# A change to a kernel

A Trainium2 kernel in raw Bass. Each change is traced through the code before it is run; then its result is given, and at the end why.

## The inputs

From the reference program:

~~~python
D_MODEL = 1024
BATCH = 1
SEQ = 1024
DEPTH = 1
HEAD_DIM = 64
FOX_HEADS = 8
FOX_WIDTH = FOX_HEADS * HEAD_DIM
MLSTM_HEADS = 8
MLSTM_QK_DIM = 32
MLSTM_V_DIM = 64
MLSTM_QK_WIDTH = MLSTM_HEADS * MLSTM_QK_DIM
MLSTM_V_WIDTH = MLSTM_HEADS * MLSTM_V_DIM
MIX_WIDTH = FOX_WIDTH + MLSTM_V_WIDTH
CONV_WIDTH = 4
FOX_BLOCK = 128
MLSTM_CHUNK = 64
SPLIT_WIDTHS = (FOX_WIDTH, FOX_WIDTH, FOX_WIDTH, FOX_HEADS,
                MLSTM_QK_WIDTH, MLSTM_QK_WIDTH, MLSTM_V_WIDTH,
                MLSTM_HEADS, MLSTM_HEADS, MLSTM_V_WIDTH)
IN_PROJ_WIDTH = sum(SPLIT_WIDTHS)
N_EXPERTS = 32
TOP_K = 4
D_EXPERT = D_MODEL
SWIGLU_ALPHA = 1.702
SWIGLU_LIMIT = 7.0
MOE_BLOCK = 128
NORM_EPS = 1e-5
kernel_name = "hymba_fox_mlstm_moe_layer"
_drawn_inputs = setup_inputs
def setup_inputs(seed: int = 0) -> dict:
    key = jax.random.key(seed)
    ks = jax.random.split(key, 20)
    n = jax.random.normal
    L = DEPTH
    return {
        "x": n(ks[0], (BATCH, SEQ, D_MODEL), jnp.float32),
        "attn_norm_w": 1.0 + 0.02 * n(ks[1], (L, D_MODEL), jnp.float32),
        "w_in": n(ks[2], (L, D_MODEL, IN_PROJ_WIDTH), jnp.float32) * D_MODEL ** -0.5,
        "fox_f_bias": 3.0 + 0.5 * n(ks[3], (L, FOX_HEADS), jnp.float32),
        "fox_q_norm_w": 1.0 + 0.02 * n(ks[4], (L, HEAD_DIM), jnp.float32),
        "fox_k_norm_w": 1.0 + 0.02 * n(ks[5], (L, HEAD_DIM), jnp.float32),
        "fox_out_norm_w": 1.0 + 0.02 * n(ks[6], (L, FOX_WIDTH), jnp.float32),
        "mlstm_conv_w": 0.5 * n(ks[7], (L, CONV_WIDTH, 2 * MLSTM_QK_WIDTH), jnp.float32),
        "mlstm_i_bias": 0.1 * n(ks[8], (L, MLSTM_HEADS), jnp.float32),
        "mlstm_f_bias": 3.0 + 0.5 * n(ks[9], (L, MLSTM_HEADS), jnp.float32),
        "mlstm_out_norm_w": 1.0 + 0.02 * n(ks[10], (L, MLSTM_V_WIDTH), jnp.float32),
        "w_out": n(ks[11], (L, MIX_WIDTH, D_MODEL), jnp.float32) * MIX_WIDTH ** -0.5,
        "moe_norm_w": 1.0 + 0.02 * n(ks[12], (L, D_MODEL), jnp.float32),
        "router_w": n(ks[13], (L, D_MODEL, N_EXPERTS), jnp.float32) * D_MODEL ** -0.5,
        "router_b": 0.01 * n(ks[14], (L, N_EXPERTS), jnp.float32),
        "expert_w_gate_up": n(ks[15], (L, N_EXPERTS, D_MODEL, 2 * D_EXPERT), jnp.float32) * D_MODEL ** -0.5,
        "expert_b_gate_up": 0.01 * n(ks[16], (L, N_EXPERTS, 2 * D_EXPERT), jnp.float32),
        "expert_w_down": n(ks[17], (L, N_EXPERTS, D_EXPERT, D_MODEL), jnp.float32) * D_EXPERT ** -0.5,
        "expert_b_down": 0.01 * n(ks[18], (L, N_EXPERTS, D_MODEL), jnp.float32),
    }
def setup_inputs(seed=0):
    import zlib
    import numpy as np
    out = dict(_drawn_inputs(seed))
    spreads = {}
    factors = {'mlstm_i_bias': 8.0, 'expert_b_gate_up': 8.0, 'expert_b_down': 8.0}
    for name, (base, spread) in spreads.items():
        noise = np.random.default_rng([zlib.crc32(name.encode()), seed]).standard_normal(out[name].shape)
        drawn = base * np.exp(spread * noise) if base else spread * noise
        out[name] = __import__('jax').numpy.asarray(drawn.astype(out[name].dtype))
    for name, factor in factors.items():
        out[name] = (out[name] * factor).astype(out[name].dtype)
    return out
~~~

## The kernel

This version passes the check below. Parts that the changes do not touch are left out, as marked.

~~~python
import math
import concourse.bass as bass
from concourse import mybir
P = 128
D = 1024
S = 1024
TT = S // P
KT = D // P
H = 8
HD = 64
QK = 32
AUG = HD + 2
# ... lines 13 to 16 left out
CH = 512
# ... lines 18 to 30 left out
def layer_kernel(nc, A, out):
# ... lines 32 to 35 left out
    KB = 1024
    A_X = base
# ... lines 38 to 43 left out
        def take(self, name, shape, dt=f32):
            n = 4
            for d in shape[1:]:
                n *= d
            t = nc.alloc_sbuf_tensor_at(name, shape, dt, offset=self.at)
            self.at += (n + 63) // 64 * 64
            assert self.at <= self.end, name
            return t
# ... lines 52 to 69 left out
    before = ext.take("before", [P, P])
# ... lines 71 to 79 left out
    xin = Region(A_W + 48 * KB, 32 * KB).take("xin", [P, TT, D])
# ... lines 81 to 96 left out
    sqr = r1s.take("sqr", [P, D])
# ... lines 98 to 101 left out
    wb1 = r1c.take("wb1", [P, D])
# ... lines 103 to 138 left out
    ps = [bank_pairs[i // 2][:, (i % 2) * CH:(i % 2 + 1) * CH] for i in range(8)]
# ... lines 140 to 146 left out
    dH2 = dram("dH2", [S, D])
# ... lines 148 to 191 left out
    def hi_of(act, t, s_done, s_hi, to):
        act.wait_ge(s_done, t + 1)
        for g in range(2):
            ins = act.activation(to[:, 4 * g:4 * g + 4, tok(t)], ps[2 * (t % 2) + g][:].rearrange("p (k c) -> p k c", k=4), ACT.Copy)
# ... lines 196 to 230 left out
    def stage12():
# ... lines 232 to 234 left out
        s_ss, s_rstd, s_xn, s_tp, s_hi, s_hT = (sem("s1_" + n) for n in ("ss", "rstd", "xn", "tp", "hi", "hT"))
# ... lines 236 to 250 left out
        s_mb, s_exin, s_ex = s2("mb"), s2("exin"), s2("ex")
# ... lines 252 to 264 left out
        with nc.Block() as block:
# ... lines 266 to 386 left out
            def _(pool):
# ... lines 388 to 406 left out
                for t in range(TT):
                    pool.wait_ge(s_ss, t + 1)
                    r = rmsA[:, t:t + 1]
                    inv_root(pool, link, r, r, D).then_inc(s_rstd, 1)
# ... lines 411 to 433 left out
                def weigh_keys(t):
                    pool.wait_ge(s_ktok, t + 1)
                    if t == 0:
                        pool.wait_ge(s_ex, 1)
# ... lines 438 to 441 left out
                def exponents(t):
# ... lines 443 to 456 left out
                def piece(t, s):
                    if t is None:
                        if s == -2:
                            exponents(0)
                        return
                    if s == 5 and t + 1 < TT:
                        exponents(t + 1)
# ... lines 464 to 478 left out
            def _(act):
                link = chain(act, "s1_act")
                def split_hi(n, q):
# ... lines 482 to 487 left out
                    act.activation(WH1[:, 2 * q:2 * q + 2], RW[:, 2 * q:2 * q + 2], ACT.Copy).then_inc(s_whi, 1)
                def squares_in(t):
                    act.wait_ge(s_x[t], 16)
                    if t >= 1:
                        act.wait_ge(s_ss, t)
                    act.activation(sqr[:], xin[:, t], ACT.Square, accum_out=rmsA[:, t:t + 1]).then_inc(s_ss, 1)
# ... lines 494 to 504 left out
                def spread(t):
# ... lines 506 to 509 left out
                    for h in range(H):
                        rows = slice(32 * (h % 4), 32 * (h % 4) + 32)
                        last = act.activation(QZ[rows, h], QKT[rows, h // 4, tok(t)], ACT.Copy)
                    last.then_inc(s_qz, 1)
                def piece(t, s):
                    if t is None:
                        if s == -2:
                            act.wait_ge(s_exin, 1)
                            act.activation(ex[:], ex[:], ACT.Exp).then_inc(s_ex, 1)
                            spread(0)
                        return
                    if s == 1 and t < TT:
# ... lines 522 to 524 left out
                        act.activation(KTOK[:, t % 2].rearrange("p (g c) -> p g c", g=2), pair(1, 2 * CH).rearrange("p (g c) -> p g c", g=2)[:, :, CH - P:CH], ACT.Copy).then_inc(s_ktok, 1)
# ... lines 526 to 548 left out
                act.activation(GH[:], graw[:], ACT.Copy).then_inc(s_ghi, 1)
                for j in range(TT):
# ... lines 551 to 553 left out
                    evict(("mv", j), ACT.Copy)
# ... lines 555 to 558 left out
                for j in range(TT):
# ... lines 560 to 566 left out
                    act.activation(U[:, j // 2, 3 + (j % 2) * CH:3 + (j % 2 + 1) * CH], ps[4 + o % RING][:], ACT.Copy).then_inc(s_free["act"], 1)
# ... lines 568 to 570 left out
                act.activation(cneg[0:H], R[0:H], ACT.Copy, scale=-1.0).then_inc(s_cn, 1)
                for b in range(2):
                    act.wait_ge(s_tr, b + 1)
                    act.activation(TR[:, 4 * b:4 * b + 4, :].rearrange("p t c -> p (t c)"), ps[b][:], ACT.Copy).then_inc(s_e, 1)
                sigmoid(2)
                sigmoid(3)
                def rounded(x):
# ... lines 578 to 584 left out
                    act.activation(parts[:, :, 0 if x[0] == "k" else 1], stage[:, STAGE_OF[x] % SR], ACT.Copy).then_inc(s_hq, 1)
                def keys_out(t):
                    for g in range(2):
                        o = OUT_OF["kt", (t, g)]
                        act.wait_ge(s_out, o + 1)
                        act.activation(KB_[:, 4 * g:4 * g + 4, tok(t)], ps[4 + o % RING][:].rearrange("p (h c) -> p h c", h=4), ACT.Copy).then_inc(s_free["act"], 1)
                for u in range(NL):
# ... lines 592 to 608 left out
                    else:
                        if early_keys(u) is not None:
                            keys_out(early_keys(u))
                        evict((kind, j), ACT.Sigmoid if kind == "mo" else ACT.Copy)
# ... lines 613 to 615 left out
            def _(dve):
# ... lines 617 to 634 left out
                def from_before(t):
                    dve.wait_ge(s_int, t + 1)
                    if t == 0:
                        dve.wait_ge(s_ex, 1)
# ... lines 639 to 963 left out
    TURNS.append(("out", NHEAD - 1))
    TURN_OF = {x: n for n, x in enumerate(TURNS)}
    BY_ACT = {x: n for n, x in enumerate(x for x in TURNS if x[0] != "out")}
    s_wr = [[nc.alloc_semaphore(f"s4_raw{c}{q}") for q in range(4)] for c in range(2)]
    def load_out_weights(sp):
        for c in range(2):
            for q in range(4):
                sp.dma_start(WRAW[c][:, 2 * q:2 * q + 2], w_out[:, 2 * q:2 * q + 2, c * CH:(c + 1) * CH]).then_inc(s_wr[c][q], 16)
    def vin(t):
        return qks[t % 4 // 2][:, 0, 4 * (t % 2):4 * (t % 2) + 4].rearrange("p h a d -> p (h a d)")
    r4 = Region(A_RAW + 32 * KB, 16 * KB)
    wb4 = r4.take("wb4", [P, D])
    xr = r4.take("xr", [P, 2, D])
    h2T = r4.take("h2T", [P, KT, P])
    r4x = Region(A_X, 52 * KB)
    WRAW = [r4x.take("WRAW0", [P, KT, CH])]
    XT = r4x.take("XT", [P, 2, 2, KT, P], f32r)
    WRAW.append(r4x.take("WRAW1", [P, KT, CH]))
    sqr4 = r4x.take("sqr4", [P, D])
    XB = 4
    x1 = Region(A_X + 32 * KB, 16 * KB).take("x1", [P, XB, D])
    idxall = ext.take("idxall", [P, SBMAX + 2, 2], u32)
    tab = ext.take("tab", [1, SSB + 1, 3], i32)
    nblk = ext.take("nblk", [1, 1], i32)
    expert = ext.take("expert", [P, SSB + 1])
    rowkey = ext.take("rowkey", [P, 2])
    E1 = ext.at
# ... lines 991 to 997 stand in the diff
    logits = r4e.take("logits", [P, TT, NE])
    NUM = SBMAX + 4
    r5 = Region(A_X + 52 * KB, 12 * KB)
    m8 = r5.take("m8", [P, TT, 8])
    e4 = r5.take("e4", [P, 2, TOPK])
    negm = r5.take("negm", [P, TT])
    zsum = r5.take("zsum", [P, TT])
    G3 = r5.take("G3", [P, 3, NE], f32r)
    ix8 = r5.take("ix8", [P, TT, 8], u32)
    ixf = r5.take("ixf", [P, TT * TOPK])
    iotaE = r5.take("iotaE", [P, NE])
    iotaR = r5.take("iotaR", [P, UN])
    iotaU = r5.take("iotaU", [P, NUM])
    tokid = r5.take("tokid", [P, TT])
    srow = r5.take("srow", [P, 1])
    onesR = r5.take("onesR", [P, P], f32r)
    beforeR = r5.take("beforeR", [P, P], f32r)
    selS = r5.take("selS", [P, TT, NE], f32r)
    selF = r5.take("selF", [P, TT, NE])
    posf = r5.take("posf", [P, TT * TOPK])
    posu = r5.take("posu", [P, TT * TOPK])
    posr = r5.take("posr", [P, TT * TOPK])
    nb = r5.take("nb", [P, NE])
    be = r5.take("be", [P, NE])
    bs = r5.take("bs", [P, NE])
    le = r5.take("le", [P, NE])
    ns = r5.take("ns", [P, NE])
# ... lines 1025 to 1060 left out
    xg = Region(ext.at + 8 * KB, 8 * KB).take("xg", [P, 2, D])
# ... lines 1062 to 1075 left out
    s_hi, s_w = nc.alloc_semaphore("s6_hi"), nc.alloc_semaphore("s6_w")
    s_sc = nc.alloc_semaphore("s6_rows_back")
    s_ic, s_xg = nc.alloc_semaphore("s6_ic"), [nc.alloc_semaphore(f"s6_xg{h}") for h in range(2)]
    def load_half(sp, c, e, hf):
        for g in range(2):
            ks = slice(hf * HK + 2 * g, hf * HK + 2 * g + 2)
            if c < GU:
                at = (c % 2) * D + (c // 2) * CH
# ... lines 1084 to 1090 left out
    def bias_of(c):
        return b_gu[:, (c % 2) * D + (c // 2) * CH:(c % 2) * D + (c // 2 + 1) * CH]
    def bias_rows(rows, j):
        return rows[:, j * CH:(j + 1) * CH]
    def split_hi(act, i, hf):
        ks = slice(hf * HK, (hf + 1) * HK)
        act.activation(VH[:, i, ks], RAW[:, i, ks], ACT.Copy).then_inc(s_hi, 1)
# ... lines 1098 to 1120 left out
    def token_part(part, h):
        t = T2[:, :, part[h]]
        return t if h == 0 else t.rearrange("p (a j) c -> p a j c", a=2)
    def tokens_hi(act, h, count):
        act.wait_ge(s_xT, count)
        act.activation(token_part(HI, h), turned_rows(h), ACT.Copy).then_inc(s_xhi, 1)
    def tokens_lo(dve, h, count):
        dve.wait_ge(s_xhi, count)
        dve.tensor_tensor(token_part(LO, h), turned_rows(h), token_part(HI, h).bitcast(f32), ALU.subtract).then_inc(s_x, 1)
    def stage3():
        def s3(n):
            return sem("s3_" + n)
        s_ld, s_vl = [[s3(f"ld{i}{b}") for b in range(2)] for i in range(2)], [s3(f"vl{b}") for b in range(4)]
        s_one = s3("one")
        s_fw, s_aug, s_const, s_hots, s_vt = (s3(n) for n in ("outw", "aug", "const", "hots", "vt"))
        s_T, s_ta, s_ka, s_qa = s3("T"), s3("turn_act"), s3("ka"), s3("qa")
        s_mx, s_nmax, s_mcol, s_S, s_P, s_pv = s3("mx"), s3("nmax"), s3("mcol"), s3("S"), s3("P"), s3("pv")
        s_whi = s3("whi")
        s_first = s3("first_queries")
        s_oe, s_o, s_sq, s_fsum, s_mix = s3("oe"), s3("o"), s3("sq"), s3("fsum"), s3("mix")
        def s4(n):
            return sem("s4_" + n)
        held.extend([*s_wr[0], *s_wr[1]])
        s_wb, s_rw, s_xr, s_st = s4("wb"), s4("rw"), [s4("x0"), s4("x1")], [s4("st0"), s4("st1")]
        s_sh = [s4("sh0"), s4("sh1")]
        s_whi1, s_wlo, s_pr, s_x1, s_ss, s_rs, s_h2, s_rT, s_h2T, s_l, s_lg = (s4(n) for n in ("hi", "w", "product", "x1d", "ss", "rs", "h2", "T", "h2T", "l", "lg"))
        s_M, s_mhi, s_mlo, s_rww = s4("M"), s4("mhi"), s4("mlo"), s4("rww")
        def s5(n):
# ... lines 1149 to 1155 stand in the diff
        s_wlo0 = s4("w0")
        s_ic0 = s5("first_rows")
        def on_sync(sp):
            def tile(t):
                for i, src in ((1, dQ), (0, dK)):
                    if i == 0 and t < EARLY:
                        continue
                    if i == 0 and t == EARLY:
                        sp.wait_ge(s_vt, TT)
                    if t >= 5:
                        sp.wait_ge(s_T, TURN_OF["prep", t - 2, 2 * i + 1 if t >= EARLY + 2 else 3] + 1)
                    sp.dma_start(qks[t % 2][:, i].rearrange("p h a d -> p (h a d)"), src[tok(t), :]).then_inc(s_ld[i][t % 2], 16)
            tile(3)
            tile(4)
            sp.dma_start(KA[CROW:CROW + 2, :, CH:S].bitcast(f32), dC[:, :, CH:S]).then_inc(s_aug, 16)
            sp.wait_ge(s_hots, 1)
            for h in range(H):
                sp.dma_start(KA[MROW:STK, h].bitcast(f32).rearrange("p (r c) -> p r c", c=P), bc(hots[MROW:STK, h].unsqueeze(1), [2 * H, TT, P])).then_inc(s_aug, 16)
            for t in range(TT):
                if t >= 4:
                    sp.wait_ge(s_vt, t - 3)
                sp.dma_start(vin(t), dV[tok(t), :]).then_inc(s_vl[t % 4], 16)
            sp.dma_start(fw[:], A["fox_out_norm_w"][0].partition_broadcast(P)).then_inc(s_fw, 16)
            for t in range(5, TT):
                tile(t)
            sp.wait_ge(s_S, UNIT_OF[1, H // 2, 0])
            load_out_weights(sp)
            sp.wait_ge(s_vt, TT)
            sp.wait_ge(s_T, TURN_OF["prep", TT - 1, 3] + 1)
            sp.dma_start(wb4[:], A["moe_norm_w"][0].partition_broadcast(P)).then_inc(s_wb, 16)
            sp.dma_start(xr[:, 0], x2[tok(0), :]).then_inc(s_xr[0], 16)
            sp.wait_ge(s_pv, NU)
            sp.wait_ge(s_T, TURN_OF["out", NHEAD - 1] + 1)
            sp.dma_start(rw[:], A["router_w"][0].rearrange("(k p) e -> p k e", p=P)).then_inc(s_rw, 16)
            sp.dma_start(wbT[:], A["moe_norm_w"][0].rearrange("(k p) -> p k", p=P), allow_slow_non_contiguous=True).then_inc(s_rw, 16)
            sp.dma_start(rb[:], A["router_b"][0].partition_broadcast(P)).then_inc(s_rw, 16)
# ... lines 1192 to 1198 stand in the diff
                    if t >= 2:
                        sp.wait_ge(s_x1, 2 * (t - 1))
                    sp.dma_start(xr[:, t % 2], x2[tok(t), :]).then_inc(s_xr[t % 2], 16)
                if t == 0:
                    for g in range(4):
                        for j in range(2):
                            sp.dma_start(bias_rows(braw[32 * g:32 * g + NE], j), bias_of(j + 2 * (g // 2))).then_inc(s_braw, 16)
                if t == TT - 1:
                    sp.wait_ge(s_M, TT)
                    load(sp, 0, 0)
                    load(sp, 1, 0)
                if t >= 1:
                    sp.wait_ge(s_h2, t)
                    sp.dma_start(dH2[tok(t - 1), :], h2[:, (t - 1) % 2]).then_inc(s_sh[(t - 1) % 2], 16)
                if t >= 3:
                    finished(t - 3)
            sp.wait_ge(s_l, TT)
            load(sp, 2, 0)
            finished(TT - 2)
            finished(TT - 1)
            sp.wait_ge(s_w, 2)
            load(sp, 3, 0)
            for i in range(2):
                sp.wait_ge(s_st[i], 16 * HT)
                sp.wait_ge(s_sh[i], 16 * HT)
        def on_gpsimd(pool):
            link = chain(pool, "s3_pool")
            pool.tensor_copy(causR[:], causal[:])
# ... lines 1227 to 1231 left out
            pool.sem_inc(s_hots, 1)
# ... lines 1233 to 1261 left out
                if n is not None:
                    squares(n)
                    if n >= 1:
                        finish(n - 1)
            finish(NHEAD - 2)
            squares(NHEAD - 1)
            finish(NHEAD - 1)
            pool.wait_ge(s_pv, NU)
            pool.wait_ge(s_S, NU)
            pool.wait_ge(s_T, TURN_OF["out", NHEAD - 1] + 1)
            pool.iota(iotaE[:], pattern=[[1, NE]], base=0, channel_multiplier=0, allow_small_or_imprecise_dtypes=True)
            pool.iota(iotaR[:], pattern=[[1, UN]], base=0, channel_multiplier=0, allow_small_or_imprecise_dtypes=True)
            pool.iota(iotaU[:], pattern=[[1, NUM]], base=0, channel_multiplier=0, allow_small_or_imprecise_dtypes=True)
            pool.iota(srow[:], pattern=[[1, 1]], base=0, channel_multiplier=1, allow_small_or_imprecise_dtypes=True)
            pool.iota(tokid[:], pattern=[[P, TT]], base=-S, channel_multiplier=1, allow_small_or_imprecise_dtypes=True).then_inc(s_it, 1)
            pool.tensor_copy(onesR[:], ones[:])
            pool.tensor_copy(beforeR[:], before[:]).then_inc(s_on, 1)
            pool.memset(absent[:, 0:1], float(S))
            pool.memset(absent[:, 1:2], float(2 * S))
            pool.memset(absent[:, 2:3], float(2 * S + 1)).then_inc(s_ixz, 1)
            pool.wait_ge(s_wb, 16)
            def gates(u):
                pool.wait_ge(s_sel, u + 1)
                pool.wait_ge(s_zr, u + 1)
                link(pool.tensor_scalar(G[:, u], G[:, u], zsum[:, u:u + 1], None, ALU.mult))
                link(pool.tensor_tensor(G[:, u], G[:, u], selF[:, u], ALU.mult))
                if u >= 1:
                    pool.wait_ge(s_gT, u)
# ... lines 1290 to 1301 stand in the diff
                link(inv_root(pool, link, r, r, D))
# ... lines 1303 to 1309 stand in the diff
                link(pool.tensor_scalar(h2[:, t % 2], x1[:, t % XB], r, None, ALU.mult))
# ... lines 1311 to 1321 stand in the diff
            pool.tensor_copy(icur[:, 0:1], idxall[:, 0, 0:1]).then_inc(s_ic0, 1)
            pool.wait_ge(s_ic0, 1)
            gather(pool, 0)
            pool.wait_ge(s_ix, 4)
            pool.tensor_copy(icur[:, 1:2], idxall[:, 0, 1:2]).then_inc(s_ic, 1)
            pool.wait_ge(s_ic, 1)
            gather(pool, 1)
            for i in range(2):
                pool.wait_ge(s_st[i], 16 * HT)
            for j in range(2):
                pool.dma_start(dG[:, j * NE:(j + 1) * NE].rearrange("(t p) e -> p t e", p=P), G[:]).then_inc(s_sc, 16)
        def on_scalar(act):
            def prepared(t, i):
                n = TURN_OF["prep", t, i]
                act.wait_ge(s_T, n + 1)
                g = i % 2
                src = ps[6 + n % 2][:].rearrange("p (h c) -> p h c", h=4)
                if i < 2:
                    act.activation(KB_[:, 4 * g:4 * g + 4, tok(t)], src, ACT.Copy).then_inc(s_ta, 1)
                    return
                if t < 4:
                    act.activation(QA[0:HD, t // 4, 4 * g:4 * g + 4, tok(t % 4)], src[HD:P], ACT.Copy).then_inc(s_first, 1)
                act.activation(QB[:, t // 4, 4 * g:4 * g + 4, tok(t % 4)], src, ACT.Copy).then_inc(s_ta, 1)
            def rows(r):
                n = TURN_OF["rows", r]
                act.wait_ge(s_T, n + 1)
                heads = slice(0, H) if r < 4 else slice(HALF * (r // 8), HALF * (r // 8) + HALF)
                act.activation(QA[CROW:STK, min(r // 4, 1), heads, tok(r % 4)], bc(ps[6 + n % 2][CROW:STK, 0:P].unsqueeze(1), [STK - CROW, heads.stop - heads.start, P]), ACT.Copy).then_inc(s_ta, 1)
# ... lines 1350 to 1356 left out
            def out_of(n):
# ... lines 1358 to 1360 left out
                act.activation(OE[0:VA, n % 2], ps[4 + n % 2][0:VA], ACT.Copy).then_inc(s_oe, 1)
# ... lines 1362 to 1372 left out
            for u in range(NU):
# ... lines 1374 to 1382 left out
                if q is not None:
                    act.wait_ge(s_wr[0][q], 16)
                    act.activation(WH[:, 0, 2 * q:2 * q + 2], WRAW[0][:, 2 * q:2 * q + 2], ACT.Copy).then_inc(s_whi, 1)
            out_of(NHEAD - 1)
            def mixed_hi(t):
                act.wait_ge(s_M, t + 1)
                if t >= 2:
                    act.wait_ge(s_pr, 2 * (t - 1))
                act.activation(XT[:, t % 2, 0].rearrange("p k c -> p (k c)"), pair(1 if t == 0 else 3, D), ACT.Copy).then_inc(s_mhi, 1)
            act.wait_ge(s_S, NU)
            mixed_hi(0)
            for q in range(4):
                act.wait_ge(s_wr[1][q], 16)
                act.activation(WH[:, 1, 2 * q:2 * q + 2], WRAW[1][:, 2 * q:2 * q + 2], ACT.Copy).then_inc(s_whi1, 1)
            def turned_out(t, g):
                act.wait_ge(s_rT, 2 * t + g + 1)
                if t >= 1:
                    act.wait_ge(s_l, t)
                act.activation(h2T[:, 4 * g:4 * g + 4].rearrange("p k c -> p (k c)"), ps[4 + g], ACT.Copy).then_inc(s_h2T, 1)
            def squares_of(t):
                act.wait_ge(s_x1, 2 * t + 2)
                if t >= 1:
                    act.wait_ge(s_ss, t)
                act.activation(sqr4[:], x1[:, t % XB], ACT.Square, accum_out=rmsB[:, t:t + 1]).then_inc(s_ss, 1)
            def exponents(u):
                act.wait_ge(s_sel, u + 1)
                act.activation(e4[:, u % 2], m8[:, u, 0:TOPK], ACT.Exp, bias=negm[:, u:u + 1], accum_out=zsum[:, u:u + 1])
                act.activation(G[:, u], logits[:, u], ACT.Exp, bias=negm[:, u:u + 1]).then_inc(s_ex, 1)
# ... lines 1411 to 1428 stand in the diff
                    turned_out(t - 1, 0)
                    turned_out(t - 1, 1)
                if t >= 2:
                    gates_kept(t - 2)
                if t == 1:
                    act.wait_ge(s_bd, 48)
                    act.activation(bd3[0:3 * NE], bdr[0:3 * NE], ACT.Copy).then_inc(s_bhi, 1)
                if t == 2:
                    act.wait_ge(s_bt, 1)
                    act.wait_ge(s_mix, NHEAD)
                    act.activation(btab[:], braw[:], ACT.Copy).then_inc(s_bt, 1)
                if t == TT - 1:
                    for hf in range(2):
                        act.wait_ge(s_raw[0][hf], 32)
                        split_hi(act, 0, hf)
# ... lines 1444 to 1451 stand in the diff
                split_hi(act, c, hf)
            act.wait_ge(s_pr, 2 * TT)
            split_first(1, 0)
            act.wait_ge(s_bT, 1)
            exponents(TT - 1)
            act.wait_ge(s_ex, TT)
# ... lines 1458 to 1469 stand in the diff
                    act.wait_ge(s_list, t - 1)
                act.activation(tokR[:, t % 2], oneR[:, t % 2], ACT.Copy, scale=tokid[:, t:t + 1]).then_inc(s_tok_r, 1)
            act.wait_ge(s_ixz, 1)
            act.wait_ge(s_list, TT)
            act.activation(idxall[0:UN, :, 0], ps[7][0:UN, 0:SBMAX + 2], ACT.Identity, bias=absent[0:UN, 0:1]).then_inc(s_ix, 1)
            act.activation(idxall[UN:P, :, 0], ps[7][0:UN, 1:SBMAX + 3], ACT.Identity, bias=absent[0:UN, 0:1]).then_inc(s_ix, 1)
            act.activation(idxall[0:UN, :, 1], ps[7][0:UN, 2:SBMAX + 4], ACT.Identity, scale=2.0, bias=absent[0:UN, 1:2]).then_inc(s_ix, 1)
            act.activation(idxall[UN:P, :, 1], ps[7][0:UN, 2:SBMAX + 4], ACT.Identity, scale=2.0, bias=absent[0:UN, 2:3]).then_inc(s_ix, 1)
            for i in range(2):
                act.wait_ge(s_st[i], 16 * HT)
            split_first(2, 0)
            split_first(2, 1)
            for h in range(2):
                tokens_hi(act, h, h + 1)
        def on_vector(dve):
            link = chain(dve, "s3_dve")
            def queries(t, i):
                g = i % 2
                dve.wait_ge(s_ta, BY_ACT["prep", t, i] + 1)
                dve.tensor_copy(QA[0:HD, t // 4, 4 * g:4 * g + 4, tok(t % 4)], QB[HD:P, t // 4, 4 * g:4 * g + 4, tok(t % 4)]).then_inc(s_qa, 1)
            def biggest_of_group(g):
                t, h, n = GROUPS[g]
                dve.wait_ge(s_mx, g + 1)
                if t >= 2 and h == 0:
                    dve.wait_ge(s_mcol, t - 1)
                dve.tensor_reduce(nmax[:, t % 2, h:h + n], group_view(g), X, ALU.max, negate=True).then_inc(s_nmax, 1)
                if h + n == H:
# ... lines 1497 to 1543 left out
                    outputs(n)
                if turned_after(u - 2) is not None:
                    sums(turned_after(u - 2))
                q = split_after(u)
                if q is not None:
                    dve.wait_ge(s_whi, q + 1)
                    dve.tensor_tensor(WL[:, 0, 2 * q:2 * q + 2], WRAW[0][:, 2 * q:2 * q + 2], WH[:, 0, 2 * q:2 * q + 2].bitcast(f32), ALU.subtract).then_inc(s_wlo0, 1)
            def mixed_lo(t):
                dve.wait_ge(s_mhi, t + 1)
                dve.tensor_tensor(XT[:, t % 2, 1].rearrange("p k c -> p (k c)"), pair(1 if t == 0 else 3, D), XT[:, t % 2, 0].bitcast(f32).rearrange("p k c -> p (k c)"), ALU.subtract).then_inc(s_mlo, 1)
            def route(t):
                dve.wait_ge(s_l, t + 1)
                dve.wait_ge(s_rs, t + 1)
                dve.scalar_tensor_tensor(out=logits[:, t], in0=ps[4][:, 0:NE], scalar=rmsB[:, t:t + 1], in1=rb[:], op0=ALU.mult, op1=ALU.add).then_inc(s_lg, 1)
                dve.wait_ge(s_lg, t + 1)
                link(dve.max(m8[:, t], logits[:, t]))
                dve.tensor_scalar(negm[:, t:t + 1], m8[:, t, 0:1], -1.0, None, ALU.mult)
                link(dve.max_index(ix8[:, t], m8[:, t], logits[:, t]))
                ks = slice(t * TOPK, (t + 1) * TOPK)
                link(dve.tensor_copy(ixf[:, ks], ix8[:, t, 0:TOPK]))
                link(dve.tensor_tensor(sel[:, ks], bc(iotaE[:].unsqueeze(1), [P, TOPK, NE]), bc(ixf[:, ks].unsqueeze(2), [P, TOPK, NE]), ALU.is_equal))
                link(dve.tensor_reduce(selF[:, t], sel[:, ks].rearrange("p k e -> p e k"), X, ALU.add))
                dve.tensor_copy(selS[:, t], selF[:, t]).then_inc(s_sel, 1)
            def residual(t, c):
                dve.wait_ge(s_pr, 2 * t + c + 1)
                if c == 0:
                    dve.wait_ge(s_xr[t % 2], 16 * (t // 2 + 1))
                if c == 0 and t >= XB:
# ... lines 1572 to 1577 stand in the diff
            outputs(NHEAD - 1)
            mixed_lo(0)
            sums(NHEAD - 1)
            for q in range(4):
                dve.wait_ge(s_whi1, q + 1)
                ks = slice(2 * q, 2 * q + 2)
                dve.tensor_tensor(WL[:, 1, ks], WRAW[1][:, ks], WH[:, 1, ks].bitcast(f32), ALU.subtract).then_inc(s_wlo, 1)
            dve.wait_ge(s_mix, NHEAD)
            dve.wait_ge(s_rw, 48)
            dve.wait_ge(s_wb, 16)
            dve.wait_ge(s_it, 1)
            dve.tensor_tensor(rw[:], rw[:], bc(wbT[:].unsqueeze(2), [P, KT, NE]), ALU.mult).then_inc(s_rww, 1)
            dve.memset(onesE[:], 1.0)
            link(dve.memset(rowkey[:], -1.0))
            for g in range(4):
                keyed = dve.tensor_scalar(rowkey[32 * g:32 * g + NE, g // 2:g // 2 + 1], srow[32 * g:32 * g + NE], -32.0 * g, None, ALU.add)
            link(keyed)
# ... lines 1595 to 1600 stand in the diff
                residual(t, 1)
                if t == 1:
                    dve.wait_ge(s_braw, 16 * 8)
                    up = braw[:, CH:2 * CH]
                    dve.tensor_scalar(up, up, 1.0, None, ALU.add).then_inc(s_bt, 1)
                if t == 2:
                    dve.wait_ge(s_bhi, 1)
                    low = slice(2 * NE, 3 * NE)
                    dve.tensor_tensor(bd3[low], bdr[low], bd3[low].bitcast(f32), ALU.subtract).then_inc(s_blo, 1)
                if t in (3, 4):
                    dve.wait_ge(s_bt, 2)
                    at = 32 if t == 3 else 96
                    rows = slice(at, at + NE)
                    dve.tensor_tensor(btab[rows], braw[rows], btab[rows].bitcast(f32), ALU.subtract)
                if t >= 1:
                    route(t - 1)
            last = TT - 1
            dve.wait_ge(s_rs, TT)
# ... lines 1619 to 1624 stand in the diff
            dve.wait_ge(s_rank, 1)
            totals = ps[6][:, TT * NE:(TT + 1) * NE]
            link(dve.tensor_scalar(nb[:], totals, 1.0 / UN, (UN - 1.0) / (2 * UN), ALU.mult, ALU.add))
            link(dve.tensor_scalar(nb[:], nb[:], MAGIC, None, ALU.add))
            link(dve.tensor_scalar(nb[:], nb[:], -MAGIC, None, ALU.add))
            link(dve.tensor_scalar(ns[:], nb[:], 1.0 / 3.0, 1.0 / 3.0, ALU.mult, ALU.add))
            link(dve.tensor_scalar(ns[:], ns[:], MAGIC, None, ALU.add))
            link(dve.tensor_scalar(ns[:], ns[:], -MAGIC, None, ALU.add))
            link(dve.scalar_tensor_tensor(out=le[:], in0=ns[:], scalar=3.0, in1=nb[:], op0=ALU.mult, op1=ALU.subtract))
            link(dve.scalar_tensor_tensor(out=nb[:], in0=le[:], scalar=2.0, in1=nb[:], op0=ALU.is_equal, op1=ALU.add))
            link(dve.tensor_tensor_scan(be[:], onesE[:], nb[:], 0.0, ALU.mult, ALU.add))
            link(dve.tensor_tensor(bs[:], be[:], nb[:], ALU.subtract))
            link(dve.scalar_tensor_tensor(out=rank[:], in0=bc(bs[:].unsqueeze(1), [P, TT, NE]), scalar=float(UN), in1=ps[6][:, 0:TT * NE].rearrange("p (t e) -> p t e", e=NE), op0=ALU.mult, op1=ALU.add))
            link(dve.tensor_tensor(prod[:].rearrange("p (t k) e -> p t k e", k=TOPK), sel[:].rearrange("p (t k) e -> p t k e", k=TOPK), bc(rank[:].unsqueeze(2), [P, TT, TOPK, NE]), ALU.mult))
            link(dve.tensor_reduce(posf[:], prod[:], X, ALU.add))
            link(dve.tensor_scalar(posu[:], posf[:], 1.0 / UN, -(UN - 1.0) / (2 * UN), ALU.mult, ALU.add))
            link(dve.tensor_scalar(posu[:], posu[:], MAGIC, None, ALU.add))
            link(dve.tensor_scalar(posu[:], posu[:], -MAGIC, None, ALU.add))
            link(dve.scalar_tensor_tensor(out=posr[:], in0=posu[:], scalar=-float(UN), in1=posf[:], op0=ALU.mult, op1=ALU.add))
            for t in range(TT):
                ks = slice(t * TOPK, (t + 1) * TOPK)
                if t >= 2:
                    dve.wait_ge(s_tok_r, t - 1)
                dve.tensor_tensor(oneR[:, t % 2], bc(iotaR[:].unsqueeze(1), [P, TOPK, UN]), bc(posr[:, ks].unsqueeze(2), [P, TOPK, UN]), ALU.is_equal).then_inc(s_one_r, 1)
# ... lines 1649 to 1654 stand in the diff
            link(dve.tensor_scalar(le[:], se[:], srow[:, 0:1], None, ALU.is_le))
            link(dve.tensor_reduce(entf[:, 0:1], le[:], X, ALU.add))
            link(dve.tensor_scalar(entf[:, 0:1], entf[:, 0:1], float(NE - 1), None, ALU.min))
            dve.tensor_scalar(diag[:], ident[:, 0:SSB + 1], entf[:, 0:1], None, ALU.mult).then_inc(s_diag, 1)
            link(dve.tensor_scalar(hot[:], iotaE[:], entf[:, 0:1], None, ALU.is_equal))
            link(dve.tensor_tensor(ns[:], ns[:], se[:], ALU.subtract))
            link(dve.scalar_tensor_tensor(out=ns[:], in0=ns[:], scalar=3.0, in1=bs[:], op0=ALU.mult, op1=ALU.add))
            link(dve.scalar_tensor_tensor(out=ns[:], in0=srow[:, 0:1].broadcast_to([P, NE]), scalar=3.0, in1=ns[:], op0=ALU.mult, op1=ALU.add))
            link(dve.tensor_tensor(ns[:], ns[:], hot[:], ALU.mult))
            link(dve.tensor_reduce(entf[:, 1:2], ns[:], X, ALU.add))
            link(dve.tensor_tensor(hot[:], be[:], hot[:], ALU.mult))
            link(dve.tensor_reduce(entf[:, 3:4], hot[:], X, ALU.add))
            link(dve.tensor_tensor(entf[:, 2:3], entf[:, 3:4], entf[:, 1:2], ALU.subtract))
            link(dve.tensor_scalar(entf[:, 2:3], entf[:, 2:3], 2.5, None, ALU.is_gt))
            dve.tensor_scalar(entf[:, 1:2], entf[:, 1:2], float(SBMAX - 1), None, ALU.min).then_inc(s_tab, 1)
            dve.tensor_copy(nblk[:], se[0:1, NE - 1:NE]).then_inc(s_blocks, 1)
            dve.wait_ge(s_exp, 1)
            link(dve.tensor_copy(expert[:], ps[2][:, 0:SSB + 1]))
            dve.tensor_scalar(hot_e[:], bc(rowkey[:].unsqueeze(2), [P, 2, P]), expert[:, 0:1], None, ALU.is_equal)
            dve.wait_ge(s_tb, 1)
            dve.tensor_copy(tab[:].rearrange("a s j -> a j s"), ps[3][0:1, 0:3 * UN].rearrange("a (j s) -> a j s", j=3)[:, :, 0:SSB + 1]).then_inc(s_blocks, 1)
            split_lo(dve, 0, 1, 2)
            for h in range(2):
                tokens_lo(dve, h, h + 1)
        def on_tensor(pe):
            def free_turn(n):
                if n >= 2:
                    x = TURNS[n - 2]
# ... lines 1683 to 1813 left out
            def gates_turned(u):
                pe.wait_ge(s_G, u + 1)
                pe.transpose(ps[4][0:3 * NE, P:2 * P], G3[:].bitcast(f32).rearrange("p j e -> p (j e)"), ident[:]).then_inc(s_gT, 1)
            def down_bias(u, c, bank):
                if c == 0:
                    pe.wait_ge(s_gt, u + 1)
                if u == 0 and c == 0:
                    pe.wait_ge(s_blo, 1)
                pe.matmul(bank, GT[0:3 * NE], bd3[0:3 * NE, c * CH:(c + 1) * CH], start=True, stop=True).then_inc(s_gb, 1)
            def project(t, c):
                for k in range(KT):
                    if c == 0 and t >= 3 and k == 2:
                        down_bias(t - 3, 0, ps[5])
                    if c == 0 and t >= 3 and k == 6:
                        pe.wait_ge(s_yd, 2 * (t - 3) + 1)
                        down_bias(t - 3, 1, ps[5])
                    if c == 1 and t >= 2 and k == 4:
                        pe.wait_ge(s_h2T, 2 * (t - 1) + 1)
                        gates_turned(t - 2)
# ... lines 1833 to 1841 left out
            def turn(t, g):
# ... lines 1843 to 1845 left out
                if t >= 2 and g == 0:
                    pe.wait_ge(s_gt, t - 1)
                if t >= 2 and g == 1 and t < TT - 1:
                    pe.wait_ge(s_yd, 2 * (t - 1))
                for i in range(4):
                    k = 4 * g + i
                    last = pe.transpose(ps[4 + g][:, i * P:(i + 1) * P], x1[:, t % XB, k * P:(k + 1) * P], ident[:])
                last.then_inc(s_rT, 1)
            def router(t):
                if t == 0:
                    pe.wait_ge(s_rww, 1)
                if 1 <= t < TT - 1:
                    pe.wait_ge(s_gt, t)
# ... lines 1859 to 1880 left out
            for c in range(2):
                down_bias(TT - 3, c, ps[c])
# ... lines 1883 to 1885 left out
            pe.wait_ge(s_yd, 2 * (TT - 2))
# ... lines 1887 to 1899 left out
            gates_turned(TT - 2)
            for c in range(2):
                down_bias(TT - 2, c, ps[2 + c])
            gates_turned(TT - 1)
            pe.wait_ge(s_btT, 2)
            for c in range(2):
                down_bias(TT - 1, c, ps[c])
# ... lines 1907 to 1927 left out
    def stage6():
# ... lines 1929 to 1960 left out
        def on_sync(sp):
            def wait(s_, value):
                sp.wait_ge(s_, value)
                sp.sem_inc(s_waited, 1)
# ... lines 1965 to 1984 left out
        def on_gpsimd(pool):
            def wait(s_, value):
                pool.wait_ge(s_, value)
                pool.sem_inc(s_waited, 1)
# ... lines 1989 to 2053 left out
            pool.sem_inc(s_hot, 1)
            pool.sem_inc(s_ecur, 1)
# ... lines 2056 to 2059 left out
        def on_scalar(act):
            def act_hi(s, a):
                act.wait_ge(s_aT, s * G2 + (a + 1) * 4)
                act.activation(A2[:, 4 * a:4 * a + 4, HI[0]], ps[4 + a].rearrange("p (k c) -> p k c", k=4), ACT.Copy, scale=1.0 / ALPHA).then_inc(s_ahi, 4)
            def block_hi(s, i):
                act.wait_ge(s_a, s * G2 + (2 + i + 1))
                act.activation(A2[:, i, HI_ALL], qa[:, (i % 2) * HC:(i % 2) * HC + NW], ACT.Copy, scale=1.0 / ALPHA).then_inc(s_ahi, 1)
# ... lines 2067 to 2079 left out
            def narrow(s):
                begin(s)
                act.sem_inc(s_sg, G2)
                act.wait_ge(s_yl, s * 2 + 2)
                act.sem_inc(s_fo, 2)
# ... lines 2085 to 2105 left out
            def wide(s):
# ... lines 2107 to 2126 left out
                for c in range(GU, NCH):
                    act.wait_ge(s_mm, s * N4 + (4 * c + 4))
                    kept, moved = of_left(c)
                    act.activation(lo2[kept], ps[2 * (c % 2) + 1][moved], ACT.Copy).then_inc(s_fo, 1)
# ... lines 2131 to 2133 left out
        def on_vector(dve):
# ... lines 2135 to 2160 left out
            def narrow(s):
                dve.sem_inc(s_clip, G2)
                dve.wait_ge(s_yl, s * 2 + 2)
                dve.sem_inc(s_yl, 2)
                dve.sem_inc(s_half, 2)
# ... lines 2166 to 2215 left out
            dve.sem_inc(s_a, 2)
            dve.sem_inc(s_ev, 2)
            dve.sem_inc(s_act, 2)
            dve.sem_inc(s_yl, 2)
# ... lines 2220 to 2223 left out
        def on_tensor(pe):
            def next_tokens(h, s):
                pe.wait_ge(s_xg[h], s * 16 + 32)
                pe.wait_ge(s_x, s * 2 + 2)
                pe.sem_inc(s_waited, 1)
# ... lines 2229 to 2251 left out
            def narrow(s):
                begin(s)
                for c in range(NCH):
# ... lines 2255 to 2261 left out
                    if c < GU:
                        biased = bias_in(o, c)
                        if c == GU - 1:
                            biased.then_inc(s_bu, 1)
# ... lines 2266 to 2279 left out
            def wide(s):
# ... lines 2281 to 2301 left out
                pe.sem_inc(s_aT, G2)
# ... lines 2303 to 2349 left out
def kernel(**inputs):
# ... lines 2351 to 2360 left out
    out = nc.dram_tensor("out_0", (1, S, D), _mybir.dt.float32, kind="ExternalOutput").ap()
# ... lines 2362 to 2364 left out
~~~

## The check

Each version is built for the chip and then run in the instruction-level simulator with its race detector on. The run must end, and the outputs must be finite and agree with the reference within bounds. A version can fail by a data race, a semaphore race, a deadlock, NaN or inf, wrong values, a read of memory that it has not written, or a refusal by the build. The simulator fills memory that was never written with NaN and refuses most reads of bytes that still belong to an earlier tile. The race detector takes semaphore waits and drains, with what follows from them, as order. Queue order serves between TensorE's matmuls and transposes, except in the row-tile case below; on another engine it does not order a compute instruction's write after an earlier compute instruction's read, whatever the distance. It also counts as data races, when nothing orders them, two engines on one PSUM bank and 32-partition quadrant, reads included; two matmuls from different row tiles of one tiling mode into one bank and quadrant; and two Pool instructions in which different Q7 cores both read or both write the same 16 partitions, the cores being counted from each operand's start partition. A wait on an engine's compute instruction covers its earlier compute instructions. Most reads of SBUF or PSUM bytes last written under another tensor's name are refused, padding included.

## Change 1, to the kernel above

~~~diff
--- before.py
+++ after.py
@@ -991,7 +991,7 @@
     r4e = Region(E1, left - (E1 - A_E))
     h2 = r4e.take("h2", [P, 2, D])
     bdr = Region(r4e.at, 4 * KB).take("bdr", [P, D])
-    yd = r4e.take("yd", [P, D])
+    r4e.take("spare", [P, D])
     bd3 = r4e.take("bd3", [P, D], f32r)
     rw = r4e.take("rw", [P, KT, NE])
     rb = r4e.take("rb", [P, NE])
@@ -1149,7 +1149,7 @@
             return sem("s5_" + n)
         s_it, s_on, s_sel, s_rank, s_one_r, s_tok_r, s_one_u, s_list = (s5(n) for n in ("iota", "ones", "sel", "rank", "one_r", "tok_r", "one_u", "list"))
         s_tab, s_tb, s_ix, s_ixz = s5("tabs"), s5("tab_rows"), s5("idx"), s5("idx_zero")
-        s_ex, s_zr, s_G, s_gT, s_gt, s_gb, s_yd, s_xo = (s5(n) for n in ("exponents", "inverse_sums", "gates", "gates_turned", "gates_kept", "down_bias", "bias_out", "x1_biased"))
+        s_ex, s_zr, s_G, s_gT, s_gt, s_gb, s_yd = (s5(n) for n in ("exponents", "inverse_sums", "gates", "gates_turned", "gates_kept", "down_bias", "bias_out"))
         s_bd, s_bhi, s_blo = s5("down_rows"), s5("down_hi"), s5("down_lo")
         s_braw, s_diag, s_exp, s_bt, s_bT, s_btT = s5("braw"), s5("diag"), s5("expert"), s5("btable"), s5("bturned"), s5("btT")
         HT = TT // 2
@@ -1192,7 +1192,7 @@
             for g in range(3):
                 sp.dma_start(bdr[NE * g:NE * g + NE], b_dn).then_inc(s_bd, 16)
             def finished(u):
-                sp.wait_ge(s_xo, u + 1)
+                sp.wait_ge(s_yd, 2 * u + 2)
                 sp.dma_start(out2[tok(u), :], x1[:, u % XB]).then_inc(s_st[u % 2], 16)
             for t in range(TT + 1):
                 if 1 <= t < TT:
@@ -1290,12 +1290,6 @@
                 link(pool.tensor_copy(G3[:, 0], G[:, u]))
                 pool.tensor_copy(G3[:, 2], G[:, u])
                 pool.tensor_tensor(G3[:, 1], G[:, u], G3[:, 0].bitcast(f32), ALU.subtract).then_inc(s_G, 1)
-            def biased(u):
-                pool.wait_ge(s_yd, 2 * u + 2)
-                pool.wait_ge(s_rT, 2 * u + 2)
-                if u == TT - 1:
-                    pool.wait_ge(s_h2, TT)
-                pool.tensor_tensor(x1[:, u % XB], x1[:, u % XB], yd[:], ALU.add).then_inc(s_xo, 1)
             for t in range(TT):
                 pool.wait_ge(s_ss, t + 1)
                 r = rmsB[:, t:t + 1]
@@ -1303,7 +1297,6 @@
                 pool.sem_inc(s_rs, 1)
                 if t == TT - 1:
                     gates(t - 1)
-                    biased(t - 2)
                     continue
                 if t >= 2:
                     pool.wait_ge(s_sh[t % 2], 16 * (t // 2))
@@ -1311,11 +1304,7 @@
                 pool.tensor_tensor(h2[:, t % 2], h2[:, t % 2], wb4[:], ALU.mult).then_inc(s_h2, 1)
                 if t >= 1:
                     gates(t - 1)
-                if t >= 2:
-                    biased(t - 2)
             gates(TT - 1)
-            biased(TT - 2)
-            biased(TT - 1)
             for i in range(2):
                 pool.wait_ge(s_sh[i], 16 * HT)
             pool.wait_ge(s_ix, 2)
@@ -1411,18 +1400,9 @@
             def gates_kept(u):
                 act.wait_ge(s_gT, u + 1)
                 act.activation(GT[0:3 * NE], ps[4][0:3 * NE, P:2 * P], ACT.Copy).then_inc(s_gt, 1)
-            def bias_out(u, c, bank):
-                act.wait_ge(s_gb, 2 * u + c + 1)
-                if c == 0 and u >= 1:
-                    act.wait_ge(s_xo, u)
-                act.activation(yd[:, c * CH:(c + 1) * CH], bank, ACT.Copy).then_inc(s_yd, 1)
             for t in range(TT):
-                if t >= 3:
-                    bias_out(t - 3, 0, ps[5])
                 if t >= 2:
                     exponents(t - 2)
-                if t >= 3:
-                    bias_out(t - 3, 1, ps[5])
                 if t + 1 < TT:
                     mixed_hi(t + 1)
                 if t >= 1:
@@ -1444,8 +1424,6 @@
                     turned_out(t, 0)
                 squares_of(t)
             turned_out(TT - 1, 1)
-            for c in range(2):
-                bias_out(TT - 3, c, ps[c])
             exponents(TT - 2)
             def split_first(c, hf):
                 act.wait_ge(s_raw[c][hf], 32)
@@ -1458,12 +1436,8 @@
             for q in range(2):
                 act.activation(btT[:, :, 4 * q:4 * q + 4], ps[q][:, 0:8 * NE].rearrange("p (g i e) -> p g i e", g=2, i=4), ACT.Copy).then_inc(s_btT, 1)
             gates_kept(TT - 2)
-            for c in range(2):
-                bias_out(TT - 2, c, ps[2 + c])
             gates_kept(TT - 1)
             split_first(1, 1)
-            for c in range(2):
-                bias_out(TT - 1, c, ps[c])
             for t in range(TT):
                 act.wait_ge(s_one_r, t + 1)
                 if t >= 2:
@@ -1572,6 +1546,14 @@
                     dve.wait_ge(s_st[t % 2], 16 * ((t - XB) // 2 + 1))
                 cols = slice(c * CH, (c + 1) * CH)
                 dve.tensor_tensor(x1[:, t % XB, cols], xr[:, t % 2, cols], ps[2 * (t % 2) + c], ALU.add).then_inc(s_x1, 1)
+            def biased(u, c, bank):
+                dve.wait_ge(s_gb, 2 * u + c + 1)
+                if c == 0:
+                    dve.wait_ge(s_ss, u + 1)
+                    dve.wait_ge(s_h2, u + 1)
+                    dve.wait_ge(s_rT, 2 * u + 2)
+                x = x1[:, u % XB, c * CH:(c + 1) * CH]
+                dve.tensor_tensor(x, x, bank, ALU.add).then_inc(s_yd, 1)
             def inverse(u):
                 dve.wait_ge(s_ex, u + 1)
                 dve.reciprocal(zsum[:, u:u + 1], zsum[:, u:u + 1]).then_inc(s_zr, 1)
@@ -1595,6 +1577,9 @@
             for t in range(TT):
                 if t >= 2:
                     inverse(t - 2)
+                if t >= 3:
+                    biased(t - 3, 0, ps[5])
+                    biased(t - 3, 1, ps[5])
                 residual(t, 0)
                 if t + 1 < TT:
                     mixed_lo(t + 1)
@@ -1619,6 +1604,8 @@
             dve.wait_ge(s_sh[last % 2], 16 * (last // 2))
             dve.scalar_tensor_tensor(out=h2[:, last % 2], in0=x1[:, last % XB], scalar=rmsB[:, last:last + 1], in1=wb4[:],
                                      op0=ALU.mult, op1=ALU.mult).then_inc(s_h2, 1)
+            for c in range(2):
+                biased(TT - 3, c, ps[c])
             route(last)
             inverse(TT - 2)
             inverse(TT - 1)
@@ -1649,6 +1636,10 @@
                 if t >= 2:
                     dve.wait_ge(s_list, t - 1)
                 dve.tensor_tensor(oneU[:, t % 2], bc(iotaU[:].unsqueeze(1), [P, TOPK, NUM]), bc(posu[:, ks].unsqueeze(2), [P, TOPK, NUM]), ALU.is_equal).then_inc(s_one_u, 1)
+            for c in range(2):
+                biased(TT - 2, c, ps[2 + c])
+            for c in range(2):
+                biased(TT - 1, c, ps[c])
             split_lo(dve, 0, 0, 1)
             link(dve.tensor_scalar(ns[:, 0:1], ns[:, 0:1], 1.0, None, ALU.max))
             link(dve.tensor_tensor_scan(se[:], onesE[:], ns[:], 0.0, ALU.mult, ALU.add))
~~~

### Trace

**Step 1, hunks in order.**
1. `yd` becomes an unused take named "spare" of the same shape. `bdr` starts at the same bytes, and later offsets do not move.
2. `s_xo` is dropped.
3. SP `finished(u)` now waits `s_yd >= 2u+2`.
4. Pool's `biased` definition goes, with its waits on `s_yd`, `s_rT` and `s_h2`.
5. Pool's calls go: in the loop, at TT-1 and at the end.
6. ACT's `bias_out` goes, with its waits on `s_gb` and `s_xo`: in the loop (`ps[5]`), for tile 5 (`ps[0..1]`), tile 6 (`ps[2..3]`) and tile 7 (`ps[0..1]`).
7. DVE gains `biased(u, c, bank)`: x1 += bank, `s_yd` +1.
8. DVE calls it for t-3 before `residual(t, 0)`, for tile 5 after the last h2, and for tiles 6 and 7 after the list loop.

**Step 2, operands and names.** The new add has x1 in SBUF, one fp32 PSUM input `[P,512]`, and its output in SBUF at exactly the input's bytes. One PSUM tensor input is legal on VectorE, and `tensor_tensor` has no two-port mode, so the exact in-place form is sound. "spare" is never read on a printed line. The space total is unchanged.

**Step 3, x1 hazards inside DVE and from others.** Is `residual(u)`'s write complete before `biased(u)` reads it? `squares_of(u)` waits `s_x1 >= 2u+2`, and `biased` waits `s_ss >= u+1`, so completion returns through ACT. The other readers are Pool's h2 (`s_h2 >= u+1`), the PE turns (`s_rT >= 2u+2`) and ACT's squares (`s_ss`). For u=7 the h2 read is on DVE itself, and `s_h2 >= 8` includes that instruction's own increment. The c=1 half inherits the c=0 waits. `s_h2` has two incrementers, but DVE's eighth follows `dve.wait_ge(s_rs, TT)`, after Pool's linked chain in iteration 7, which is behind h2(6). Value 7 therefore cannot be met by the wrong one.

**Step 4, first trip, t=3.** DVE waits `s_gb >= 1`. PE gives it in `project(3,0)` at k=2, after `s_gt >= 1` and `s_blo`. `s_gt` 1 is ACT's `gates_kept(0)` in iteration 2, from `gates_turned(0)` in `project(2,1)`, from Pool `gates(0)`, from `inverse(0)` at DVE iteration 2. `s_blo` is DVE iteration 2. All lie behind DVE's position. PE at k=6 waits `s_yd >= 1`, given by `biased(0,0)`, then issues c=1; `biased(0,1)` waits `s_gb >= 2`. `residual(3,0)` waits `s_pr`, which comes after that. No cycle. `project(3,0)` needs `mixed_lo(3)`, issued in DVE iteration 2.

**Step 5, a middle trip and the last.** For t=6, `biased(3)` needs `s_gb` 7 and 8, `s_ss` 4, `s_h2` 4, `s_rT` 8, all from iteration 3 or from `project(6,0)`. `turn(5,1)` waits `s_yd >= 8`, which is `biased(3,1)`. At t=7, `biased(4)` gives `s_yd` 10, and `turn(6,1)` waits 10.

After the loop, DVE waits `s_rs >= 8`, does h2, then `biased(5)` on `ps[0..1]`. Can PE's printed `s_yd >= 12` block what DVE needs first? `s_rs` 8 needs `squares_of(7)`, which follows `turned_out(7,0)` on ACT. The passing ACT also ran `turned_out(7,1)` before `bias_out(5)`, so PE must issue both turns before that wait. No cycle appears, and `route(last)` comes afterwards.

**Step 6, bank 5.** `turn(t,1)` rewrites `ps[5]` after `s_yd >= 2(t-1)`, now DVE's read. `turn(7,1)` has no such wait. Its x1 input comes from `residual(7,1)`, issued after `biased(4,1)`; the wait lines of `turn` are left out, but any wait for that data covers the earlier read. In the other direction, `down_bias(t-3,0)` writes `ps[5]` after `s_gt >= t-2`, and `gates_kept(t-3)` follows ACT's `turned_out(t-2,1)` read. `turned_out(t, 1)` reads bank 5 only after `s_rT` from `turn(t, 1)`. DVE and ACT do not meet there.

**Step 7, GT after losing the `s_gb` waits.** `bias_out(t-3,1)` used to hold ACT before `gates_kept(t-2)` overwrote `GT`. Does PE still read `GT` then? `gates_kept(t-2)` waits `s_gT >= t-1`, from a transpose in `project(t,1)`, behind both `down_bias(t-3)` matmuls of `project(t,0)`. The Trainium skill's TensorE page has matmuls completing in program order, so the reads are over. At the tail, `gates_turned(6)` stands after `down_bias(5)`, and `gates_turned(7)` after `down_bias(6)`.

**Step 8, stores and slot reuse.** `residual(4)` waits `s_st[0] >= 16` from `finished(0)`, issued on `s_yd` 2 (DVE iteration 3). Could `finished(2)` on the same semaphore fill the count? It needs `s_yd` 6, from DVE iteration 5, after `residual(4,0)` passed its wait. Likewise `finished(4)` needs iteration 7, after the 32-wait in iteration 6, and `finished(5)` needs `biased(5)`, after `residual(7)`'s wait. Later waits are totals of 64.

**Step 9, the tail.** DVE runs the one_r/one_u loop, then `biased(6)` and `biased(7)`. The loop needs `s_tok_r` and `s_list`. ACT makes tokR after `gates_kept(7)`, hence after PE's `gates_turned(7)`; since `down_bias(7)` follows that turn in contiguous lines, the list matmuls are later on PE. `s_gb` 16 therefore precedes them. ACT's s_st wait comes after its tokR loop and idxall, so DVE can reach `s_yd` 16. A PE wait for `s_yd` above 12 before the lists would now hang; the lines after `down_bias(TT-1)` are left out, and no printed line has one.

Banks 2 and 3 are reused for expert and tables, whose inputs follow `s_diag` and `s_tab`, both after the new DVE reads. Banks 0 and 1 get the btable turns after `s_yd` 12. Their next use after tile 7 is left out.

**Step 10, Pool's lost waits.** Gather 0 writes `xg`, which may overlap `bdr`/`bd3`; lines between are left out. Previously `s_yd` 16 held it. Now `s_ix >= 2` follows `s_list >= 8`, behind `down_bias(7)` in PE order, so the `bd3` reads are complete. `bdr`'s readers finished before `s_blo`. `h2` is held by `s_sh` 64. `yd`'s writes no longer exist. The gather can now finish before `biased(7)`; the lines of the token turns are left out.

**Step 11, weighing.** Values are the same sums in the same order. The riskiest new access is DVE's in-place x1 write, closed by `dve.wait_ge(s_ss, u + 1)`, `dve.wait_ge(s_h2, u + 1)` and `dve.wait_ge(s_rT, 2 * u + 2)`. What remains is the unprinted PE tail: a hang on an early `s_yd` wait, or a clash on banks 0 and 1. No printed line shows either, so the forecast is that the version will pass.

Verdict before the run: it passes the check (chance of passing: 86 in 100).

### Result

The version passed the check. It also gave the right result on a Trainium2 chip.

## Why change 1 passed

A near version failed with a data race:

~~~text
RaceCondition: Single-core race (core 0)
READ(x1_139) without proper synchronization with prior op WRITE(x1_139) which is DVE instruction #466, but this READ is only synchronized with DVE instructions through #465. The current op is SDMA packets on HWDGE queue of SP (qSPDynamicHW) engines 0,1,2,3,4,5,6,7,8,9,10,11,12,13,14,15 (#183 on engine 0).
Prior Instruction I-6351 : DVE TensorTensor wait:S[s5_down_bias]>=2 out=[dt.float32@x1_139_set+512:[[4096, 128], [1, 512]]] in=[dt.float32@x1_139_set+512:[[4096, 128], [1, 512]], dt.float32@banks4_5_set+512:[[1024, 128], [1, 512]]] op=AluOpType.add  update:S[s5_bias_out]++1
[cut]
~~~

From that version to this one:

~~~diff
--- before.py
+++ after.py
@@ -1150,5 +1150,5 @@
         s_it, s_on, s_sel, s_rank, s_one_r, s_tok_r, s_one_u, s_list = (s5(n) for n in ("iota", "ones", "sel", "rank", "one_r", "tok_r", "one_u", "list"))
         s_tab, s_tb, s_ix, s_ixz = s5("tabs"), s5("tab_rows"), s5("idx"), s5("idx_zero")
-        s_ex, s_zr, s_G, s_gT, s_gt, s_gb, s_yd, s_xo = (s5(n) for n in ("exponents", "inverse_sums", "gates", "gates_turned", "gates_kept", "down_bias", "bias_out", "x1_biased"))
+        s_ex, s_zr, s_G, s_gT, s_gt, s_gb, s_yd = (s5(n) for n in ("exponents", "inverse_sums", "gates", "gates_turned", "gates_kept", "down_bias", "bias_out"))
         s_bd, s_bhi, s_blo = s5("down_rows"), s5("down_hi"), s5("down_lo")
         s_braw, s_diag, s_exp, s_bt, s_bT, s_btT = s5("braw"), s5("diag"), s5("expert"), s5("btable"), s5("bturned"), s5("btT")
@@ -1193,5 +1193,5 @@
                 sp.dma_start(bdr[NE * g:NE * g + NE], b_dn).then_inc(s_bd, 16)
             def finished(u):
-                sp.wait_ge(s_xo, u + 1)
+                sp.wait_ge(s_yd, 2 * u + 2)
                 sp.dma_start(out2[tok(u), :], x1[:, u % XB]).then_inc(s_st[u % 2], 16)
             for t in range(TT + 1):
@@ -1554,8 +1554,5 @@
                     dve.wait_ge(s_rT, 2 * u + 2)
                 x = x1[:, u % XB, c * CH:(c + 1) * CH]
-                added = dve.tensor_tensor(x, x, bank, ALU.add)
-                added.then_inc(s_yd, 1)
-                if c == 1:
-                    dve.sem_inc(s_xo, 1)
+                dve.tensor_tensor(x, x, bank, ALU.add).then_inc(s_yd, 1)
             def inverse(u):
                 dve.wait_ge(s_ex, u + 1)
~~~

The place most easily broken is the store in `finished(u)`, which reads a whole `x1` slot right after DVE's in-place bias add. Here `dve.tensor_tensor(x, x, bank, ALU.add).then_inc(s_yd, 1)` puts the increment on the add itself. Each u contributes two, c=0 then c=1, so `sp.wait_ge(s_yd, 2 * u + 2)` passes only when both halves are written.

The near version kept `s_yd` on the add, but SP waited on `s_xo`, raised by a separate `dve.sem_inc(s_xo, 1)`. The Trainium skill's PSUM page, under engine versus sequencer instructions, says that a sequencer instruction waits only for earlier work to be dispatched, so its increment is no sign of completion. The message fits: I-6351 waits `s5_down_bias` >= 2 and writes at +512 from `banks4_5` +512, which is u=0, c=1, `ps[5]`. It updates only `s5_bias_out`. The SP queue's read of `x1_139` was ordered through DVE #465 only, not #466. Likely #465 is the c=0 half: PE's `pe.wait_ge(s_yd, 2 * (t - 3) + 1)` stands between it and the c=1 product.

The rule comes from the skill page, and the message confirms it. `pool.sem_inc(s_rs, 1)` also stands alone, but follows `link(inv_root(...))`. The near version on a chip: not run.

The trace in hindsight. No single step reached the deciding point. Step 8 says `finished(0)` is "issued on s_yd 2", and the count is right: 2·0+2, two increments per tile. It never says that the increment rides on the add, which is what the near version lacked. Step 11 named the in-place write as the riskiest access, not the store after it. Steps 3, 6 and 7 close the other `x1`, bank 5 and `GT` hazards soundly.

One detail is false. Step 5 places `s_rT` 8 "from iteration 3 or from project(6,0)", but `turn(3,1)` first waits `s_yd >= 4`, given by `biased(1,1)` in DVE iteration 4 after `project(4,0)`. It therefore comes in iteration 4, which is still ahead of `biased(3)` in iteration 6, so the step's conclusion stands. Steps 6, 9 and 10 also leaned on left-out lines. The pass settles their doubts for the checker: no early `s_yd` wait hangs PE, and nothing clashes on banks 0 and 1.

To carry over. When a completion signal moves to another engine or another semaphore, check that the increment a DMA waits for is attached to the last writing instruction or to a later compute instruction of its engine, or follows a wait or an explicit drain that covers it, rather than being a bare `sem_inc` behind it.
